# A change to a kernel

A Trainium2 kernel in raw Bass. Each change is traced through the code before it is run; then its result is given, and at the end why.

## The inputs

From the reference program:

~~~python
D_MODEL = 1024
BATCH = 1
SEQ = 256
DEPTH = 2
N_A_LAYERS = DEPTH // 2
N_B_LAYERS = DEPTH - N_A_LAYERS
MLSTM_HEADS = 4
MLSTM_INNER = 2 * D_MODEL
MLSTM_HEAD_DIM = MLSTM_INNER // MLSTM_HEADS
CONV_WIDTH = 4
MLSTM_CHUNK = 128
ATTN_HEADS = 16
ATTN_HEAD_DIM = D_MODEL // ATTN_HEADS
MOBA_BLOCK = 256
MOBA_TOPK = 3
MOBA_QCHUNK = 32
N_EXPERTS = 16
N_GROUPS = 4
EXPERTS_PER_GROUP = N_EXPERTS // N_GROUPS
MOE_TOPK = 2
D_FF_EXPERT = 512
MOE_ROW_BLOCK = 256
DEEPNORM_ALPHA = (2.0 * DEPTH) ** 0.25
DEEPNORM_BETA = (8.0 * DEPTH) ** -0.25
LN_EPS = 1e-5
N_MOD_PER_LAYER = 6
D_FF = 2816
FFN_RESID = 0.5
EPS = 1e-6
GM_WIDTH = 512
GM_GROUPS = 4
GM_GROUP_DIM = GM_WIDTH // GM_GROUPS
GM_CHUNK = 128
MLA_HEADS = 8
MLA_Q_RANK = 384
MLA_KV_RANK = 256
MLA_NOPE = 64
MLA_ROPE = 32
MLA_QK_DIM = MLA_NOPE + MLA_ROPE
MLA_V = 64
MLA_WIDTH = MLA_HEADS * MLA_V
ROPE_THETA = 10000.0
Q_BLOCK = 128
SSD_HEADS = 8
SSD_HEAD_DIM = 64
SSD_INNER = SSD_HEADS * SSD_HEAD_DIM
SSD_GROUPS = 2
def setup_inputs(seed=0):
    out = dict(first_inputs(seed))
    for name, value in second_inputs(seed + 1).items():
        if name != "x":
            out[name + "_2"] = value
    return out
def setup_inputs(seed=0):
    import zlib
    import numpy as np
    out = dict(_drawn_inputs(seed))
    spreads = {}
    factors = {'a_gn_g': 8.0,
     'a_skip': 8.0,
     'gm_v_norm_2': 7.39,
     'mla_q_norm_2': 8.0,
     'mla_kv_norm_2': 5.56,
     'mla_q_gain_2': 8.0,
     'mla_k_gain_2': 8.0,
     'ssd_conv_b_2': 3.019}
    for name, (base, spread) in spreads.items():
        noise = np.random.default_rng([zlib.crc32(name.encode()), seed]).standard_normal(out[name].shape)
        drawn = base * np.exp(spread * noise) if base else spread * noise
        out[name] = __import__('jax').numpy.asarray(drawn.astype(out[name].dtype))
    for name, factor in factors.items():
        out[name] = (out[name] * factor).astype(out[name].dtype)
    return out
~~~

## The kernel

This version passes the check below. Parts that the changes do not touch are left out, as marked.

~~~python
from contextlib import ExitStack
import numpy as np
import concourse.bass as bass
from concourse import mybir
F32 = mybir.dt.float32
F32R = mybir.dt.float32r
I32 = mybir.dt.int32
ALU = mybir.AluOpType
ACT = mybir.ActivationFunctionType
AX = mybir.AxisListType
P = 128
T = 256
TT = T // P
D = 1024
DC = D // P
# ... lines 16 to 27 left out
AH = 16
AD = D // AH
NE = 16
NGRP = 4
# ... lines 32 to 44 left out
SH = 8
# ... lines 46 to 55 left out
WSLOTS = 4
WCOLS = DC * (512 + SH)
ADA_FIRST = 4
ADA_UNITS = (DEPTH * 6 + 2) * D // 512
ADA_MID = 3 * D * 2 // 512
# ... lines 61 to 63 left out
ADA_NORM = {"ln00": [ADA_UNITS - 2, ADA_UNITS - 1, ADA_MID + 4, ADA_MID + 5],
# ... lines 65 to 69 left out
PAIR_UNITS = 6
# ... lines 71 to 89 left out
class Signal:
    def __init__(self, sem):
        self.sem, self.seen = sem, {}
    def upto(self, who, n=1):
        self.seen[who] = self.seen.get(who, 0) + n
        return self.seen[who]
def build(nc, A, out):
    ctx = ExitStack()
    with ctx:
        def sb(name, shape, dt=F32):
            return ctx.enter_context(nc.sbuf_tensor(name, shape, dt))
        def sem(name):
# ... lines 102 to 111 stand in the diff
            pass
        x_hi = sb("x_hi", [P, DC, T])
        with nc.sbuf_tensor("ada_parts", [P, DC * T], F32) as ada_parts:
            pass
        x_lo = sb("x_lo", [P, DC, T])
        with nc.sbuf_tensor("SQ", [P, DC, T], F32) as SQ:
            pass
        sq_lo = sb("sq_lo", [P, DC, T])
# ... lines 120 to 125 left out
        with nc.sbuf_tensor("S_pair", [P, TT, T], F32) as S_pair:
            pass
        neg_st = sb("neg_st", [P, TT, T])
        gap("behind_s", LINES - 64)
        neg_qk = sb("neg_qk", [P, TT, T])
        alibi = sb("alibi", [P, TT, T])
        slot_no = sb("slot_no", [P, SLOTS])
# ... lines 133 to 139 stand in the diff
        gainb = sb("gainb", [P, 2, DEPTH, QK])
        wr = sb("wr", [P, DC, NE])
        wif = H[:, 0:4, :].rearrange("p k t -> p (k t)").rearrange("p (k n) -> p k n", k=DIC)
        bif = sb("bif", [NH, 2])
        brb = sb("brb", [P, NE])
        dtb = sb("dtb", [P, DEPTH, SH])
        alb = sb("alb", [P, DEPTH, SH])
        dsk = sb("dsk", [P, DEPTH, SI // P])
        posi = sb("posi", [P, TT], I32)
# ... lines 149 to 156 stand in the diff
        nrm = sb("nrm", [P, 2, T])
        sm = sb("sm", [P, 540])
        cT = sb("cT", [P, DC])
        with nc.sbuf_tensor("arena", [P, 18904], F32) as arena:
            pass
        with ExitStack() as overlay:
            def part(name, shape):
                return overlay.enter_context(nc.sbuf_tensor(name, shape, F32))
            part("before_y", [P, 5232])
            y_hi, y_lo = (part(name, [P, 4, T]) for name in ("y_hi", "y_lo"))
            part("before_w", [P, 8320 - 7280])
            wt_merge = [part(name, [P, WBUFS, DC * P]) for name in ("wm_hi", "wm_lo")]
        with ExitStack() as overlay:
            part("before_slots", [P, 5728])
            slots4 = part("slots4", [P, TT, 4, SLOTS])[:, :, :, :]
        with ExitStack() as overlay:
            wt_mix = [part(name, [P, 2, DC * P]) for name in ("wx_hi", "wx_lo")]
# ... lines 174 to 179 stand in the diff
        gap("behind_w_lo", LINES - 16)
        h_split = sb("h_split", [P, DC, 2, T])
# ... lines 182 to 188 left out
        def ysum(m):
            return yacc[m // 2][:, (m % 2) * T:(m % 2 + 1) * T]
        def view(off, *shape, parts=P):
            n = int(np.prod(shape))
            v = arena[0:parts, off:off + n]
            if len(shape) == 2:
                return v.rearrange("p (a b) -> p a b", a=shape[0])
            if len(shape) == 3:
                return v.rearrange("p (a b c) -> p a b c", a=shape[0], b=shape[1])
            return v
# ... lines 199 to 213 left out
        w_landed = [sem(f"w_landed{i}") for i in range(WSLOTS)]
# ... lines 215 to 229 left out
        h_ready = Signal(sem("h_ready"))
        h2_ready = Signal(sem("h2_ready"))
# ... lines 232 to 268 left out
        w_hi_ready, w_lo_ready = ([sem(f"{name}_{part}_ready") for name in ("gate", "up", "down")]
# ... lines 270 to 272 left out
        y1_summed = sem("y1_summed")
        sum_done = sem("sum_done")
        part_scattered = sem("part_scattered")
        normed = Signal(sem("normed"))
# ... lines 277 to 286 left out
        flagged = sem("flagged")
        scattered = sem("scattered")
# ... lines 289 to 294 stand in the diff
        prob_ready = Signal(sem("prob_ready"))
        rope_in = Signal(sem("rope_in"))
# ... lines 297 to 320 left out
        def bank_of(name):
            return bank[uses[name] % 4]
        def full(name):
            k = uses[name]
            return bank_full[k % 4], k // 4 + 1
# ... lines 326 to 331 left out
        def moe_slot(l, n):
# ... lines 333 to 337 left out
            return (wring[:, (moe_first[l][0] + j - MOE_AHEAD) % WSLOTS, 0:size],)
# ... lines 339 to 342 left out
            j = n % MOE_SLOTS
            return moe_landed[j], 16 * len(moe_slot(l, n)) * (l * len(range(j, PAIRS * PAIR_UNITS, MOE_SLOTS)) + n // MOE_SLOTS + 1)
# ... lines 345 to 350 stand in the diff
            if k == 2:
                o = m * 2 * cols
                return wring[:, tags.index(tag) % WSLOTS, o:o + 2 * cols].rearrange("p (k n) -> p k n", k=2)
            return wring[:, tags.index(tag) % WSLOTS, 0:k * cols].rearrange("p (k n) -> p k n", k=k)[:, :, m * P:(m + 1) * P]
        def part_tile(lo, phase, q):
            k, cols = split[phase][1][q][2:4]
            n = cols if k == 2 else P
            w = (wt_w_in if phase == "w_in" else wt_mix if "mix" in phase else wt_merge)[lo]
# ... lines 359 to 408 left out
        gbc = view(8192, NE, T)
        gT = view(12288, T, parts=NE)
        sg_o, sgw_o, hid_o = (view(12544 + 256 * i, T) for i in range(3))
        gate_t, mask_t, number_t, gate_o = (
            sm[:, a:a + TT * NE].rearrange("p (n m) -> p n m", n=TT) for a in (0, 304, 336, 200))
# ... lines 414 to 420 stand in the diff
        yA, yB, yC = (view(1024 * i, 4, T) for i in range(3))
        zs = view(10368, 4, T)
# ... lines 423 to 456 left out
        def _(pe):
            mm = nc.tensor.matmul
            def fill(name):
                k = len(uses)
                uses[name] = k
                if k >= 4:
                    pe.wait_ge(bank_drained[k % 4], k // 4)
                return bank[k % 4]
            def filled(name, ins):
                ins.then_inc(bank_full[uses[name] % 4], 1)
            def weights(tag, wait=True):
                u = len(tags)
                tags.append(tag)
                freed.append(None)
                if wait:
                    pe.wait_ge(w_landed[u % WSLOTS], 48 * (u // WSLOTS + 1))
                return wring[:, u % WSLOTS, :]
            def used_by(name):
                freed[-1] = full(name)
            def product(name, w, rhs, fresh=None, part=P):
                b = fill(name)
                n = w.shape[1]
                for k in range(n):
                    if fresh is not None:
                        pe.wait_ge(fresh.sem, fresh.upto("pe"))
                    last = mm(b[0:part, 0:T], w[:, k, :], rhs[:, k, :], start=(k == 0), stop=(k == n - 1))
                filled(name, last)
            def part_product(phase, q, hi, lo, fresh=False):
# ... lines 485 to 487 left out
                for i, (w, x) in enumerate(((0, hi), (1, hi), (0, lo))):
# ... lines 489 to 491 left out
                    for k in range(n):
                        if fresh and i != 1:
                            ready = x_lo_ready if i else x_hi_ready
# ... lines 495 to 498 left out
            def out_product(l, q, hf, m):
# ... lines 500 to 502 left out
                w_hi, w_lo = (part_tile(lo, phase, q) for lo in range(2))
                for a in range(2):
# ... lines 505 to 508 left out
                    for i in range(TT):
                        for n, (x, w) in enumerate(((x_hi, w_hi), (x_hi, w_lo), (x_lo, w_hi))):
                            last = mm(yacc[2 * hf + i][:, :], x[:, k, i * P:(i + 1) * P].bitcast(F32R),
                                      w[:, a, :].bitcast(F32R), start=(k == n == 0), stop=(k == DC - 1 and n == 2),
                                      skip_group_check=True)
# ... lines 514 to 540 left out
            def ada_unit(n):
# ... lines 542 to 550 left out
                for k in range(DC):
                    g = 32 * (k % 4)
                    last = mm(b[g:g + 32, :], cT[:, k:k + 1].broadcast_to([P, 32]), w[:, k, :], start=(k < 4), stop=(k >= DC - 4),
                              skip_group_check=True)
# ... lines 555 to 685 left out
            def layer_norm(tag):
                units = ADA_NORM.get(tag, [])
                if tag == "ln01":
                    ada_unit(units[0])
                column_sums(f"{tag}.mean", X, DC, sum_ready)
                if tag == "ln00":
                    ada_unit(units[0])
                elif tag == "ln01":
                    ada_turn(units[0])
                    ada_unit(units[1])
                column_sums(f"{tag}.var", SQ, DC, squared)
                if tag == "ln00":
                    ada_unit(units[1])
                    ada_turn(units[0])
                elif tag == "ln01":
                    ada_unit(units[2])
                    ada_turn(units[1])
                elif tag == "ln10":
                    ada_unit(units[0])
# ... lines 705 to 729 left out
            def swiglu(tag):
# ... lines 731 to 733 left out
                def up(i, j, fresh=False):
                    for g in range(2):
# ... lines 736 to 740 left out
                        def whole(c, start, stop):
                            return mm(b[:, :], r(w_hi[:, j % 2, g, c * HB:(c + 1) * HB]),
                                      r(h_split[:, c, :, :].rearrange("p a t -> p (a t)")), start=start, stop=stop,
                                      skip_group_check=True)
# ... lines 745 to 841 left out
            def moe(l):
                def gather(q):
                    def tile(k, n, part):
                        b = bank_of(f"moe{l}.xg{q}.{k // 2}")
                        for i in range(TT):
                            last = mm(b[:, (k % 2) * T:(k % 2 + 1) * T], part[:, i, k, :].bitcast(F32R),
                                      slots4[:, i, :, :].rearrange("p e s -> p (e s)").bitcast(F32R),
                                      start=(k % 2 == n == i == 0), stop=(k % 2 == n == 1 and i == TT - 1),
                                      skip_group_check=True)
# ... lines 851 to 886 left out
                def unit(p, n, k):
# ... lines 888 to 899 left out
                def scatter(p):
                    for step in ("S", "d0", "d1"):
                        pe.wait_ge(*drained(f"moe{l}.{step}{p}"))
                    for m in range(DC):
                        if p == PAIRS - 1 and m and m % 2 == 0:
                            last.then_inc(part_scattered, 1)
                        for n, part in enumerate((ye_hi, ye_lo)):
                            last = mm(ysum(m), part[:, m * P:(m + 1) * P].bitcast(F32R), S_e[p % 2].bitcast(F32R),
                                      start=(p == n == 0 and m % 2 == 0), stop=(p == PAIRS - 1 and n == 1 and m % 2 == 1),
                                      skip_group_check=True)
# ... lines 910 to 943 left out
            def general(l, last_uses):
# ... lines 945 to 957 left out
                with pe.Fori(0, NE * (FE // HB)) as i:
# ... lines 959 to 965 left out
                    for m in range(DC):
                        last = mm(ysum(m), wring[:, 2, m * P:(m + 1) * P], hid_o, start=False, stop=False,
                                  skip_group_check=True)
                    last.then_inc(over_down[l], 1)
            def attention(tag, heads, q_of, k_of, v_of, before=None, after=None):
                def scores(h):
                    if before:
                        before(h)
                    b = fill(f"{tag}.s{h}")
                    mm(b[:, 0:P], q_of(h)[:, 0:P], k_of(h)[:, 0:P], start=True, stop=True)
                    filled(f"{tag}.s{h}", mm(b[:, T:2 * T], q_of(h)[:, P:T], k_of(h), start=True, stop=True))
                def turn(h):
                    pe.wait_ge(prob_ready.sem, prob_ready.upto("pe"))
                    b = fill(f"{tag}.p{h}")
                    E = Es[h % 3]
                    nc.tensor.transpose(b[:, 0:P], E[:, 0, 0:P], ident[:, :])
                    nc.tensor.transpose(b[:, P:T], E[:, 1, 0:P], ident[:, :])
                    filled(f"{tag}.p{h}", nc.tensor.transpose(b[:, T + P:2 * T], E[:, 1, P:T], ident[:, :]))
                def values(h):
                    pe.wait_ge(*drained(f"{tag}.p{h}"))
                    b = fill(f"{tag}.o{h}") if h % 2 == 0 else bank_of(f"{tag}.o{h - 1}")
                    r = 64 * (h % 2)
                    mm(b[r:r + 64, 0:T], v_of(h, 0), PTs[h % 2][:, 0, :], start=True, stop=False)
                    last = mm(b[r:r + 64, P:T], v_of(h, 1), PTs[h % 2][:, 1, P:T], start=False, stop=True)
                    if h % 2:
                        filled(f"{tag}.o{h - 1}", last)
                for it in range(heads + 3):
                    if it < heads:
                        scores(it)
                    if 2 <= it < heads + 2:
                        turn(it - 2)
                    if it >= 3:
                        values(it - 3)
                    if after:
# ... lines 1000 to 1014 stand in the diff
                    ada_turn(ADA_NORM["ln01"][2 + n])
                unit = {}
                for n in range(2):
                    for name in ("bk", "bq", "bo"):
# ... lines 1019 to 1041 stand in the diff
                        freed[unit[f"bo{c // 4}"]] = y1_summed, (DC // 2) * (c + 1)
                def before(h):
                    if h % 2 == 0:
                        pe.wait_ge(*drained(f"bk{h // 2}"))
                        pe.wait_ge(*drained(f"bq{h // 2}"))
                def after(it):
                    if it == 2:
                        for n in range(2):
                            for i in range(TT):
                                pe.wait_ge(*drained(f"bv{n}.{i}"))
                    if it % 2 == 0 and it // 2 + 1 < DC:
                        project(it // 2 + 1)
                    if it % 2 and it >= 5:
                        out_sum((it - 5) // 2)
# ... lines 1056 to 1069 left out
            for l in range(DEPTH):
# ... lines 1071 to 1076 left out
                def unit(tag, k, n):
# ... lines 1078 to 1084 left out
                weights(f"{t}cq", wait=False)
# ... lines 1086 to 1094 left out
                weights(f"{t}xbc0", wait=False)
# ... lines 1096 to 1227 left out
        def _(act):
            f = nc.scalar.activation
            def evac(name, dst, src=None, func=ACT.Copy, last=True, **kw):
                act.wait_ge(*full(name))
                ins = f(dst, bank_of(name)[0:dst.shape[0], 0:T] if src is None else src, func, **kw)
                if last:
                    ins.then_inc(drain_sem(name), 1)
# ... lines 1235 to 1246 left out
            def ada(n):
                evac(f"ada{n}", adar[n % 2], bank_of(f"ada{n}")[:, :])
# ... lines 1249 to 1290 left out
            for h in range(NH):
# ... lines 1292 to 1316 left out
                f(W[:, 1, P:T], W[:, 1, P:T], ACT.Exp, bias=ucol[:, NH + h:NH + h + 1]).then_inc(wexp_ready.sem, 1)
# ... lines 1318 to 1320 left out
            def squares(fresh, moved=None):
                for k in range(DC):
                    if moved is None:
                        act.wait_ge(fresh.sem, fresh.upto("act"))
                    else:
                        act.wait_ge(*drained(f"{moved}{k}"))
                    f(SQ[:, k, :], X[:, k, :], ACT.Square).then_inc(squared.sem, 1)
            def ada_turned(a, i):
# ... lines 1329 to 1334 stand in the diff
                    ada(units[0])
                squares(centered)
                if tag == "ln00":
                    ada(units[0])
                elif tag == "ln01":
# ... lines 1340 to 1345 stand in the diff
                        offset = lnv[:, 2 * n + 1, k:k + 1] if dst is not X else vec("ln_b", (2 * DEPTH - 1) * DC + k)
                        if dst is X:
                            f(h_split[:, k, 0, :].bitcast(F32R), X[:, k, :], ACT.Identity, scale=vec("ffn1", k),
                              bias=lnv[:, 0, k:k + 1]).then_inc(h_hi_ready.sem, 1)
                        f(dst[:, k, :], dst[:, k, :], ACT.Identity, bias=offset).then_inc(ready.sem, 1)
# ... lines 1351 to 1359 stand in the diff
                if phase % 3 == 1:
                    f(x_std[:, 0:1], eps_rms[:, :], ACT.Sqrt)
# ... lines 1362 to 1367 left out
                f(x_std, x_ss, ACT.Sqrt, scale=1.0 / D, bias=eps_rms[:, :]).then_inc(std_ready.sem, 1)
            def scale_rows():
                act.wait_ge(rows_scaled.sem, rows_scaled.upto("act"))
                f(row_scale, yacc[0][:, 0:T], ACT.Copy).then_inc(rbc_ready.sem, 1)
            def routing(l):
                act.wait_ge(*drained(f"logT{l}"))
                f(sm[:, 32:64], sm[:, 32:64], ACT.Exp).then_inc(router_exp.sem, 1)
                for n in range(2 * TT):
                    half, i = divmod(n, TT)
                    act.wait_ge(tok_turned, 2 * TT * l + n + 1)
                    f(tok_hi[:, i, :, half * (P // 2):(half + 1) * (P // 2)].bitcast(F32R),
                      yacc[n][:, :].rearrange("p (c k) -> p k c", k=DC), ACT.Copy).then_inc(tok_split, 1)
# ... lines 1380 to 1390 left out
            def moe(l):
# ... lines 1392 to 1396 left out
                for p in range(PAIRS):
# ... lines 1398 to 1404 left out
                    for n in range(2):
                        name = f"moe{l}.d{n}{p}"
                        act.wait_ge(*full(name))
                        f(ye_hi[:, n * 512:(n + 1) * 512].bitcast(F32R), bank_of(name)[:, :], ACT.Copy).then_inc(ye_ready, 1)
                with act.If(flag > 0):
                    act.wait_ge(over_filled[l], 1)
                    f(gT, bank[0][0:NE, 0:T], ACT.Copy).then_inc(over_moved[l], 1)
# ... lines 1412 to 1419 left out
            def swiglu(tag, n, gain, l, phase, ahead=False):
                k0, d0, u0 = uses[f"{tag}.0"], n * STEPS, tags.index(f"{tag}.0")
                def high(i, j, part):
                    u = u0 + j
                    act.wait_ge(w_landed[u % WSLOTS], i * 48 + 48 * (u // WSLOTS + 1))
                    f(w_hi[:, j % 2, part, :].bitcast(F32R), wring[:, u % WSLOTS, part * DC * HB:(part + 1) * DC * HB],
                      ACT.Copy).then_inc(w_hi_ready[part], 1)
                def step(i, j, ahead=2):
                    first = isinstance(i, int) and i == j == 0
                    for g in range(2):
# ... lines 1430 to 1433 left out
                        f(right[:, g, :], bank[k % 4][:, T:2 * T], ACT.Copy).then_inc(right_ready, 1)
# ... lines 1435 to 1452 left out
                for kk in range(0 if tag == "f10" else DC // 2):
                    act.wait_ge(*full(f"{tag}.x{kk}"))
# ... lines 1455 to 1468 left out
            def attention(tag, heads, o, after=None):
                def exps(h):
                    act.wait_ge(score_ready.sem, score_ready.upto("act"))
                    S, E, c = Ss[h % 2], Es[h % 3], 64 + 8 * (h % 2)
                    f(E[:, 0, 0:P], S[:, 0, 0:P], ACT.Exp, bias=sm[:, c:c + 1], accum_out=sm[:, c + 2:c + 3])
                    f(E[:, 1, :], S[:, 1, :], ACT.Exp, bias=sm[:, c + 1:c + 2], accum_out=sm[:, c + 3:c + 4]) \
                        .then_inc(prob_exp.sem, 1)
                def turned(h):
                    name = f"{tag}.p{h}"
                    evac(name, PTs[h % 2][:, 0, :], last=False)
                    evac(name, PTs[h % 2][:, 1, P:T], bank_of(name)[:, T + P:2 * T])
                for it in range(heads + 3):
                    if it < heads:
                        exps(it)
# ... lines 1483 to 1489 stand in the diff
            routing(0)
            moe(0)
            act.wait_ge(rope_in.sem, rope_in.upto("act"))
# ... lines 1493 to 1512 stand in the diff
            swiglu("f10", 0, "ffn1", 0, 0, True)
            layer_norm("ln11", [(X, x_ready)])
            act.wait_ge(xt_turned, 4)
            act.wait_ge(h_lo_ready.sem, h_lo_ready.upto("act", DC))
            for n in range(4):
                hf, i = divmod(n, 2)
                f(Xt[:, i, hf * 512:(hf + 1) * 512], yacc[n][:, :], ACT.Copy).then_inc(xt_moved, 1)
            for l in range(DEPTH):
# ... lines 1521 to 1525 left out
                for k in range(DC):
# ... lines 1527 to 1530 left out
                    f(x_hi[:, k, :].bitcast(F32R), H[:, k, :], ACT.Copy).then_inc(x_hi_ready.sem, 1)
# ... lines 1532 to 1556 left out
                for n, src in enumerate((Qt, Kt)):
# ... lines 1558 to 1569 left out
                    f(qksq, src.rearrange("p i h d -> p (i h d)"), ACT.Square).then_inc(qkss_ready.sem, 1)
# ... lines 1571 to 1600 left out
                def decay_terms(h):
                    for i, n in ((0, P), (1, T)):
                        last = f(Mh[h % 2][:, i, 0:n], upper[:, i, 0:n], ACT.Identity, scale=da[:, i, h:h + 1],
                                 bias=minus_da[:, i, h:h + 1])
# ... lines 1605 to 1651 left out
        def _(dve):
            v = nc.vector
            tt, ts, stt = v.tensor_tensor, v.tensor_scalar, v.scalar_tensor_tensor
# ... lines 1655 to 1659 left out
            def moved(name, ins):
                ins.then_inc(drain_sem(name), 1)
# ... lines 1662 to 1670 left out
            def ada(n):
                dve.wait_ge(*full(f"adaT{n}"))
                src = bank_of(f"adaT{n}")[:, :].rearrange("p (m g c) -> p m g c", m=4, g=4)[:, :, :, 0]
                moved(f"adaT{n}", v.tensor_reduce(mods[:, 4 * n:4 * n + 4], src, AX.X, ALU.add))
# ... lines 1675 to 1800 left out
            for h in range(NH):
# ... lines 1802 to 1808 left out
                for i in range(TT):
                    dve.wait_ge(*full(f"v{h}.{i}"))
# ... lines 1811 to 1815 left out
                dve.wait_ge(*full(f"mbc{h}"))
# ... lines 1817 to 1820 left out
                dve.wait_ge(*full(f"mS{h}"))
# ... lines 1822 to 1830 left out
            def layer_norm(tag, layer, s, outs=(), between=None):
# ... lines 1832 to 1845 left out
                for m in range(DC):
                    if s == 0 and layer == 0:
                        dve.wait_ge(y0_summed, (NH - 1) * (DC // 2) + m // 2 + 1)
                    elif s == 0:
                        dve.wait_ge(y1_summed, (DC - 1) * (DC // 2) + m // 2 + 1)
# ... lines 1851 to 1856 left out
                dve.wait_ge(*full(f"{tag}.mean"))
                moved(f"{tag}.mean", ts(nrm[:, 1, :], bank_of(f"{tag}.mean")[:, 0:T], -1.0 / D, None, ALU.mult))
                dve.wait_ge(*drained(f"{tag}.mean"))
                for m in range(DC):
                    tt(X[:, m, :], X[:, m, :], nrm[:, 1, :], ALU.add).then_inc(centered.sem, 1)
# ... lines 1862 to 1864 left out
                link(v.reciprocal(nrm[:, 0, :], nrm[:, 0, :]))
                if not outs:
                    for m in range(DC):
                        stt(X[:, m, :], X[:, m, :], g[:, m:m + 1], nrm[:, 0, :], ALU.mult, ALU.mult).then_inc(normed.sem, 1)
# ... lines 1869 to 1878 stand in the diff
                        last = stt(X[:, m, :], X[:, m, :], lnv[:, 4, m:m + 1], nrm[:, 0, :], ALU.mult, ALU.mult)
                    link(last)
                    for m in range(DC):
                        last = ts(X[:, m, :], X[:, m, :], lnv[:, 5, m:m + 1], None, ALU.add)
# ... lines 1883 to 1889 left out
            def tokens_low(l, n):
# ... lines 1891 to 1893 left out
                tt(tok_lo[:, i, :, half_row].bitcast(F32R), yacc[n][:, :].rearrange("p (c k) -> p k c", k=DC),
                   tok_hi[:, i, :, half_row], ALU.subtract).then_inc(tok_lowered, 1)
            def routing(l):
# ... lines 1897 to 1900 left out
                dve.wait_ge(*full(f"logits{l}"))
                moved(f"logits{l}", v.tensor_copy(nrm[0:NE, 1, :], bank_of(f"logits{l}")[0:NE, 0:T]))
                dve.wait_ge(*full(f"logT{l}"))
# ... lines 1904 to 2006 left out
            def swiglu(tag, n, gain, l, ahead):
                k0, d0, u0 = uses[f"{tag}.0"], n * STEPS, tags.index(f"{tag}.0")
                def low(i, j, part):
                    dve.wait_ge(w_hi_ready[part], i * BODY + (d0 + j + 1))
                    tt(w_lo[:, j % 2, part, :].bitcast(F32R),
                       wring[:, (u0 + j) % WSLOTS, part * DC * HB:(part + 1) * DC * HB], w_hi[:, j % 2, part, :],
                       ALU.subtract).then_inc(w_lo_ready[part], 1)
                def step(i, j, ahead=2):
# ... lines 2015 to 2045 left out
                if tag == "f10":
                    for k in range(DC):
                        dve.wait_ge(h_hi_ready.sem, h_hi_ready.upto("dve"))
                        dve.wait_ge(x_ready.sem, x_ready.upto("dve"))
                        stt(h_split[:, k, 1, :].bitcast(F32R), X[:, k, :], vec(gain, l * DC + k), h_split[:, k, 0, :],
                            ALU.mult, ALU.subtract).then_inc(h_lo_ready.sem, 1)
# ... lines 2052 to 2061 left out
                for j in range(2 if tag == "f10" else early, 2):
                    for part in range(2):
                        low(0, j, part)
                low(0, 0, 2)
                turns, rest = swiglu_turns(STEPS)
                for j in range(BODY):
                    step(0, j)
                with dve.Fori(1, turns) as i:
                    for j in range(BODY):
# ... lines 2071 to 2077 stand in the diff
                def scores(h):
                    name, c, S = f"{tag}.s{h}", 64 + 8 * (h % 2), Ss[h % 2]
                    dve.wait_ge(*full(name))
                    b = bank_of(name)
                    score(h, S[:, 0, 0:P], b[:, 0:P], 0, P)
                    moved(name, score(h, S[:, 1, :], b[:, T:2 * T], 1, T))
                    dve.wait_ge(*drained(name))
                    link(v.tensor_reduce(sm[:, c + 4:c + 6], S, AX.X, ALU.max))
                    ts(sm[:, c:c + 2], sm[:, c + 4:c + 6], -1.0, None, ALU.mult).then_inc(score_ready.sem, 1)
                def normed(h):
                    c, E = 64 + 8 * (h % 2), Es[h % 3]
                    dve.wait_ge(prob_exp.sem, prob_exp.upto("dve"))
# ... lines 2090 to 2099 stand in the diff
                c1 = 6.28125
                c2 = float(np.float32(np.round((two_pi - c1) * 2.0 ** 22) / 2.0 ** 22))
                c3 = float(np.float32(two_pi - c1 - c2))
                magic = 1.5 * 2.0 ** 23
# ... lines 2104 to 2130 left out
                residual()
                norm_ada("ln00")
                rotary_angles()
# ... lines 2134 to 2141 stand in the diff
            def later():
                residual()
                norm_ada("ln10")
# ... lines 2145 to 2148 left out
            def half_step(n):
# ... lines 2150 to 2152 left out
                for y in range(4):
# ... lines 2154 to 2159 left out
                    stt(x, yacc[y][:, :], 0.5, x, ALU.mult, ALU.add).then_inc(xt_ready, 1)
            layer_norm("ln11", 1, 1, between=lambda: ffn_weights(0))
            for l in range(DEPTH):
# ... lines 2163 to 2165 left out
                for k in range(DC):
                    kk, a = divmod(k, 2)
                    name = f"mx{l}.x{kk}"
                    dve.wait_ge(*full(name))
# ... lines 2170 to 2186 left out
                for name, src, n, gain, r in (("cq", cq, 3, "qn", 0), ("ckv", ckv, 2, "kvn", 1)):
                    dve.wait_ge(*drained(f"{t}{name}ms"))
# ... lines 2189 to 2196 left out
                dve.wait_ge(*full(f"{t}dt"))
# ... lines 2198 to 2332 left out
        def _(sp):
# ... lines 2334 to 2339 left out
            def load(tag, *pieces):
# ... lines 2341 to 2345 left out
                for n, (src, k) in enumerate(pieces):
                    cols = src.shape[1]
# ... lines 2348 to 2351 left out
            def ada(n):
                load(f"ada{n}", (A["w_ada"][:, n * 512:(n + 1) * 512], DC))
            def swiglu(tag, sources):
                u0, d0 = nxt[0], freed[nxt[0]][1] - 1
                assert tags[u0] == f"{tag}.0"
                def step(i, j):
# ... lines 2358 to 2376 left out
            def moe(l, units):
# ... lines 2378 to 2380 left out
                for p in range(PAIRS):
# ... lines 2382 to 2384 left out
                    for m in range(PAIR_UNITS):
# ... lines 2386 to 2394 left out
                        src, e = mats[n % PAIR_UNITS // 2], 2 * (n // PAIR_UNITS) + n % 2
# ... lines 2396 to 2421 left out
            def ffn(w_in, w_out):
                def sources(i, j):
                    def cols(o):
# ... lines 2425 to 2475 left out
            for n in range(2):
                cols = slice(n * 512, (n + 1) * 512)
# ... lines 2478 to 2512 left out
        def _(pool):
# ... lines 2514 to 2540 left out
            g.affine_select(out=neg_st[:, :, :], in_=neg_st[:, :, :], compare_op=ALU.is_ge, fill=NEG, **c_less_r)
            g.affine_select(out=neg_qk[:, :, :], in_=neg_qk[:, :, :], compare_op=ALU.is_ge, fill=NEG, **r_less_c)
# ... lines 2543 to 2548 stand in the diff
                for q in range(len(tiles)):
                    pool.wait_ge(wt_hi_ready, first + q + 1)
                    g.tensor_tensor(part_tile(1, f"mix{l}", q).bitcast(F32R), raw_tile(f"mix{l}", q),
                                    part_tile(0, f"mix{l}", q), ALU.subtract).then_inc(wt_lo_ready, 1)
# ... lines 2553 to 2573 left out
~~~

## The check

Each version is built for the chip and then run in the instruction-level simulator with its race detector on. The run must end, and the outputs must be finite and agree with the reference within bounds. A version can fail by a data race, a semaphore race, a deadlock, NaN or inf, wrong values, a read of memory that it has not written, or a refusal by the build. The simulator fills memory that was never written with NaN and refuses most reads of bytes that still belong to an earlier tile. The race detector takes semaphore waits and drains, with what follows from them, as order. Queue order serves between TensorE's matmuls and transposes, except in the row-tile case below; on another engine it does not order a compute instruction's write after an earlier compute instruction's read, whatever the distance. It also counts as data races, when nothing orders them, two engines on one PSUM bank and 32-partition quadrant, reads included; two matmuls from different row tiles of one tiling mode into one bank and quadrant; and two Pool instructions in which different Q7 cores both read or both write the same 16 partitions, the cores being counted from each operand's start partition. A wait on an engine's compute instruction covers its earlier compute instructions. Most reads of SBUF or PSUM bytes last written under another tensor's name are refused, padding included.

## Change 1, to the kernel above

~~~diff
--- before.py
+++ after.py
@@ -102,10 +102,14 @@
             return ctx.enter_context(nc.semaphore(name))
         def gap(name, n):
             sb(name, [P, n])
+        with nc.sbuf_tensor("wring_lo", [P, WSLOTS, WCOLS], F32) as wring_lo:
+            pass
         wring = sb("wring", [P, WSLOTS, WCOLS])
         with nc.sbuf_tensor("Xt", [P, TT, D], F32) as Xt:
             pass
         X = sb("X", [P, DC, T])
+        with nc.sbuf_tensor("hq_lo", [P, DC, T], F32) as hq_lo:
+            pass
         H = sb("H", [P, DC, T])
         gap("before_x_hi", 80)
         with nc.sbuf_tensor("H2", [P, DC, T], F32) as H2:
@@ -133,7 +137,11 @@
         over_flag = sb("over_flag", [1, DEPTH], I32)
         mods = sb("mods", [P, 112])
         lnv = sb("lnv", [P, 6, DC])
+        rank4 = sb("rank4", [P, NGRP])
+        rank16 = sb("rank16", [P, NE])
         with nc.sbuf_tensor("expert_half", [P, D * FE // P // 2], F32) as expert_half:
+            pass
+        with nc.sbuf_tensor("bvo_hi", [P, 2, D], F32) as bvo_hi:
             pass
         gmw = sb("gmw", [P, DEPTH, GMG, P])
         bsb = sb("bsb", [P, DEPTH, GMG, P])
@@ -149,8 +157,6 @@
         posf = sb("posf", [P, TT])
         invf = sb("invf", [P, HR])
         trig = sb("trig", [P, 2, TT, HR])
-        rank4 = sb("rank4", [P, NGRP])
-        rank16 = sb("rank16", [P, NE])
         eps_ln = sb("eps_ln", [P, 1])
         eps_rms = sb("eps_rms", [P, 1])
         one_c = sb("one_c", [P, 1])
@@ -174,6 +180,13 @@
         with ExitStack() as overlay:
             part("before_w_in", [P, 12416])
             wt_w_in = [part(name, [P, WBUFS, DC * P]) for name in ("wi_hi", "wi_lo")]
+        with ExitStack() as overlay:
+            part("before_oa", [P, 6160])
+            oa_hi = part("oa_hi", [P, DC, T])
+            part("before_hq", [P, 8304 - 8208])
+            hq_hi = part("hq_hi", [P, DC, T])
+            part("before_bkq", [P, 10624 - 10352])
+            bkq_hi = part("bkq_hi", [P, 4, DC * P])
         w_hi = sb("w_hi", [P, 2, 3, DC * HB])
         gap("before_w_lo", 16)
         w_lo = sb("w_lo", [P, 2, 3, DC * HB])
@@ -289,6 +302,9 @@
         over_landed, over_filled, over_moved, over_up, over_silu, over_scaled, over_hid, over_down = (
             [sem(f"over_{what}{l}") for l in range(DEPTH)]
             for what in ("landed", "filled", "moved", "up", "silu", "scaled", "hid", "down"))
+        bw_hi_ready, bw_lo_ready, bv_used = sem("bw_hi_ready"), sem("bw_lo_ready"), sem("bv_used")
+        hk_lo_ready, hq_lo_ready = Signal(sem("hk_lo_ready")), Signal(sem("hq_lo_ready"))
+        oa_hi_ready = Signal(sem("oa_hi_ready"))
         down_done = Signal(sem("down_done"))
         score_ready = Signal(sem("score_ready"))
         prob_exp = Signal(sem("prob_exp"))
@@ -345,6 +361,30 @@
         def moe_unit_used(l, n):
             p, m = divmod(n, PAIR_UNITS)
             return full(f"moe{l}.{('g', 'u', 'd1')[m // 2]}{p}")
+        bw_tiles = [("bv", k) for k in range(2 * DC)]
+        for m in range(3):
+            bw_tiles += [("bk", m), ("bq", m)]
+        for c, ms in enumerate(((3,), (4, 5), (6,), (7,))):
+            bw_tiles += [("bo", c)]
+            for m in ms:
+                bw_tiles += [("bk", m), ("bq", m)]
+        bw_tiles += [("bo", c) for c in range(4, DC)]
+        def bw_count(name, i):
+            return bw_tiles.index((name, i)) + 1
+        def bw_raw(ring, name, i):
+            n, c = divmod(i, DC if name == "bv" else 4)
+            w = ring[:, tags.index(f"{name}{n}") % WSLOTS, :]
+            if name == "bv":
+                return w[:, c * 512:(c + 1) * 512]
+            if name == "bo":
+                return w[:, c * D:(c + 1) * D]
+            return w[:, 0:DC * 512].rearrange("p (k n) -> p k n", k=DC)[:, :, c * P:(c + 1) * P]
+        def bw_hi(name, i):
+            if name == "bv":
+                return bvo_hi[:, i // 2 % 2, i % 2 * 512:(i % 2 + 1) * 512]
+            if name == "bo":
+                return bvo_hi[:, i % 2, :]
+            return bkq_hi[:, 2 * (i % 2) + (name == "bq"), :].rearrange("p (k n) -> p k n", k=DC)
         split = {}
         def raw_tile(phase, q):
             _, tag, k, cols, m = split[phase][1][q]
@@ -414,7 +454,8 @@
         qa = view(0, DC, T)
         ka = view(2048, DC, T)
         va = view(4096, TT, D)
-        oa = view(6144, DC, T)
+        hk_hi, hk_lo, oa_lo = sq_lo, x_hi, x_lo
+        AHEAD_O = 4
         Es = [view(15320 + 512 * i, TT, T) for i in range(3)]
         Ss = [view(16856 + 512 * i, TT, T) for i in range(2)]
         PTs = [view(17880 + 512 * i, TT, T) for i in range(2)]
@@ -1000,15 +1041,25 @@
                         after(it)
             def moba():
                 for n in range(2):
-                    w = weights(f"bv{n}")[:, 0:DC * 512].rearrange("p (k n) -> p k n", k=DC)
-                    for i in range(TT):
-                        b = fill(f"bv{n}.{i}")
-                        for k in range(DC):
-                            if n == i == 0:
-                                pe.wait_ge(h2_ready.sem, h2_ready.upto("pe"))
-                            last = mm(b[:, :], H2[:, k, i * P:(i + 1) * P], w[:, k, :],
-                                      start=(k == 0), stop=(k == DC - 1))
-                        filled(f"bv{n}.{i}", last)
+                    weights(f"bv{n}", wait=False)
+                    b = [fill(f"bv{n}.{i}") for i in range(TT)]
+                    for k in range(DC):
+                        w_hi, w_lo = bw_hi("bv", DC * n + k), bw_raw(wring_lo, "bv", DC * n + k)
+                        pe.wait_ge(bw_hi_ready, bw_count("bv", DC * n + k))
+                        if n == 0:
+                            pe.wait_ge(h2_ready.sem, h2_ready.upto("pe"))
+                        for step, (x, w) in enumerate(((hk_hi, w_hi), (hk_hi, w_lo), (hk_lo, w_hi))):
+                            if step == 1:
+                                pe.wait_ge(bw_lo_ready, bw_count("bv", DC * n + k))
+                            if step == 2 and n == 0:
+                                pe.wait_ge(hk_lo_ready.sem, hk_lo_ready.upto("pe"))
+                            for i in range(TT):
+                                last = mm(b[i][:, :], x[:, k, i * P:(i + 1) * P].bitcast(F32R), w.bitcast(F32R),
+                                          start=(k == step == 0), stop=(k == DC - 1 and step == 2), skip_group_check=True)
+                                if k == DC - 1 and step == 2:
+                                    filled(f"bv{n}.{i}", last)
+                        if k < DC - 1:
+                            last.then_inc(bv_used, 1)
                     used_by(f"bv{n}.{TT - 1}")
                     if n == 0:
                         ada_unit(ADA_NORM["ln01"][3])
@@ -1019,23 +1070,34 @@
                         unit[f"{name}{n}"] = len(tags)
                         tags.append(f"{name}{n}")
                         freed.append(None)
-                def landed(tag, k, cols):
-                    u = unit[tag]
-                    pe.wait_ge(w_landed[u % WSLOTS], 48 * (u // WSLOTS + 1))
-                    return wring[:, u % WSLOTS, 0:k * cols].rearrange("p (k n) -> p k n", k=k)
                 def project(m):
                     n, c = divmod(m, 4)
-                    for name, src, fresh in (("bk", H2, None), ("bq", H, h_ready if m == 0 else None)):
-                        w = landed(f"{name}{n}", DC, 512)
-                        product(f"{name}{m}", w[:, :, c * P:(c + 1) * P], src, fresh)
+                    for name, hi, lo in (("bk", hk_hi, hk_lo), ("bq", hq_hi, hq_lo)):
+                        b = fill(f"{name}{m}")
+                        w_hi, w_lo = bw_hi(name, m), bw_raw(wring_lo, name, m)
+                        pe.wait_ge(bw_hi_ready, bw_count(name, m))
+                        for step, (w, x) in enumerate(((w_hi, hi), (w_hi, lo), (w_lo, hi))):
+                            if step == 2:
+                                pe.wait_ge(bw_lo_ready, bw_count(name, m))
+                            for k in range(DC):
+                                if m == 0 and name == "bq" and step < 2:
+                                    ready = (h_ready, hq_lo_ready)[step]
+                                    pe.wait_ge(ready.sem, ready.upto("pe"))
+                                last = mm(b[:, 0:T], w[:, k, :].bitcast(F32R), x[:, k, :].bitcast(F32R),
+                                          start=(k == step == 0), stop=(k == DC - 1 and step == 2))
+                        filled(f"{name}{m}", last)
                         if c == 3:
                             freed[unit[f"{name}{n}"]] = full(f"{name}{m}")
                 def out_sum(c):
-                    w = landed(f"bo{c // 4}", 4, D)
+                    w_hi, w_lo = bw_hi("bo", c), bw_raw(wring_lo, "bo", c)
+                    pe.wait_ge(bw_lo_ready, bw_count("bo", c))
                     pe.wait_ge(*drained(f"moba.o{2 * c}"))
                     for m in range(DC):
-                        last = mm(ysum(m), w[:, c % 4, m * P:(m + 1) * P], oa[:, c, :], start=(c == 0 and m % 2 == 0),
-                                  stop=(c == DC - 1 and m % 2 == 1), skip_group_check=True)
+                        for step, (w, x) in enumerate(((w_hi, oa_hi[:, c, :]), (w_lo, oa_hi[:, c, :]),
+                                                       (w_hi, oa_lo[:, c % AHEAD_O, :]))):
+                            last = mm(ysum(m), w[:, m * P:(m + 1) * P].bitcast(F32R), x.bitcast(F32R),
+                                      start=(c == step == 0 and m % 2 == 0),
+                                      stop=(c == DC - 1 and step == 2 and m % 2 == 1), skip_group_check=True)
                         if m % 2:
                             last.then_inc(y1_summed, 1)
                     if c % 4 == 3:
@@ -1329,6 +1391,22 @@
                 name = f"adaT{a}"
                 evac(name, ada_raw[i].rearrange("p (m g) -> p m g", m=4),
                      bank_of(name)[:, :].rearrange("p (m g c) -> p m g c", m=4, g=4)[:, :, :, 0])
+            def moba_high(name, i):
+                u = tags.index(f"{name}{i // (DC if name == 'bv' else 4)}")
+                act.wait_ge(w_landed[u % WSLOTS], 48 * (u // WSLOTS + 1))
+                if name == "bv" and i >= 4:
+                    n, k = divmod(i - 4, DC)
+                    if k < DC - 1:
+                        act.wait_ge(bv_used, (DC - 1) * n + k + 1)
+                    else:
+                        act.wait_ge(*full(f"bv{n}.{TT - 1}"))
+                elif name == "bo":
+                    act.wait_ge(*full(f"bv1.{TT - 1}"))
+                    if i >= 2:
+                        act.wait_ge(y1_summed, (DC // 2) * (i - 1))
+                elif name != "bv":
+                    act.wait_ge(*full(f"{name}{i - 2}" if i >= 2 else f"ada{ADA_NORM['ln01'][3]}"))
+                f(bw_hi(name, i).bitcast(F32R), bw_raw(wring, name, i), ACT.Copy).then_inc(bw_hi_ready, 1)
             def layer_norm(tag, outs):
                 units = ADA_NORM.get(tag, [])
                 if tag == "ln01":
@@ -1340,6 +1418,20 @@
                     ada_turned(units[0], 0)
                     ada(units[1])
                 evac(f"{tag}.var", nrm[:, 0, :], func=ACT.Sqrt, scale=1.0 / D, bias=eps_ln[:, :])
+                if tag == "ln01":
+                    for k in range(4):
+                        moba_high("bv", k)
+                    for n, (src, dst, ready) in enumerate(((H2, hk_hi, h2_ready), (H, hq_hi, h_ready))):
+                        if n:
+                            ada(units[2])
+                            ada_turned(units[1], 1)
+                        for k in range(DC):
+                            act.wait_ge(normed.sem, normed.upto("act"))
+                            f(dst[:, k, :].bitcast(F32R), src[:, k, :], ACT.Identity, bias=lnv[:, 2 * n + 1, k:k + 1]) \
+                                .then_inc(ready.sem, 1)
+                            if k >= 4:
+                                moba_high("bv", 4 * n + k)
+                    return
                 for n, (dst, ready) in enumerate(outs):
                     for k in range(DC):
                         act.wait_ge(normed.sem, normed.upto("act"))
@@ -1351,9 +1443,6 @@
                 if tag == "ln00":
                     ada(units[1])
                     ada_turned(units[0], 0)
-                elif tag == "ln01":
-                    ada(units[2])
-                    ada_turned(units[1], 1)
                 elif tag == "ln10":
                     ada(units[0])
             def token_scale(phase):
@@ -1483,7 +1572,13 @@
                     if 2 <= it < heads + 2:
                         turned(it - 2)
                     if it >= 4 and it % 2 == 0:
-                        evac(f"{tag}.o{it - 4}", o[:, (it - 4) // 2, :])
+                        if o is not None:
+                            evac(f"{tag}.o{it - 4}", o[:, (it - 4) // 2, :])
+                        else:
+                            name = f"{tag}.o{it - 4}"
+                            act.wait_ge(*full(name))
+                            f(oa_hi[:, (it - 4) // 2, :].bitcast(F32R), bank_of(name)[:, 0:T], ACT.Copy) \
+                                .then_inc(oa_hi_ready.sem, 1)
                     if after:
                         after(it)
             layer_norm("ln00", [(H, h_ready)])
@@ -1493,20 +1588,33 @@
             for a in range(2):
                 last = f(trig[:, a, :, :], trig[:, a, :, :], ACT.Sin)
             last.then_inc(rope_ready.sem, 1)
-            layer_norm("ln01", [(H2, h2_ready), (H, h_ready)])
+            layer_norm("ln01", [])
             for n in range(2):
                 for i in range(TT):
                     evac(f"bv{n}.{i}", va[:, i, n * 512:(n + 1) * 512], bank_of(f"bv{n}.{i}")[:, :])
                 if n == 0:
                     ada(ADA_NORM["ln01"][3])
                 ada_turned(ADA_NORM["ln01"][2 + n], 2 + n)
+                if n == 0:
+                    for name, ks in (("bv", range(DC + 4, 2 * DC)), ("bk", range(1)), ("bq", range(1)), ("bk", range(1, 2)),
+                                     ("bq", range(1, 2))):
+                        for k in ks:
+                            moba_high(name, k)
             def projected(it):
                 m = it // 2 + 1
                 if it % 2 == 0 and m < DC:
                     evac(f"bk{m}", ka[:, m, :])
                     evac(f"bq{m}", qa[:, m, :], scale=AD ** -0.5)
+                    if it >= 0 and m + 1 < DC:
+                        moba_high("bk", m + 1)
+                        if it != 4:
+                            moba_high("bq", m + 1)
+                if it == 5:
+                    moba_high("bq", 4)
+                elif it % 2:
+                    moba_high("bo", (it - 1) // 2 if it < 5 else (it - 3) // 2)
             projected(-2)
-            attention("moba", AH, oa, projected)
+            attention("moba", AH, None, projected)
             layer_norm("ln10", [(H, h_ready)])
             routing(1)
             moe(1)
@@ -1869,10 +1977,17 @@
                     normed.upto("dve", DC)
                     return
                 for n, (dst, _, _, ready) in enumerate(outs):
-                    for m in range(DC):
-                        stt(dst[:, m, :], X[:, m, :], lnv[:, 2 * n, m:m + 1], nrm[:, 0, :], ALU.mult, ALU.mult) \
-                            .then_inc(normed.sem, 1)
-                    ready.upto("dve", DC)
+                    for m in range(DC + 1):
+                        if m < DC:
+                            stt(dst[:, m, :], X[:, m, :], lnv[:, 2 * n, m:m + 1], nrm[:, 0, :], ALU.mult, ALU.mult) \
+                                .then_inc(normed.sem, 1)
+                        if tag == "ln01" and m:
+                            hi, lo, lo_ready = ((hk_hi, hk_lo, hk_lo_ready), (hq_hi, hq_lo, hq_lo_ready))[n]
+                            dve.wait_ge(ready.sem, ready.upto("dve"))
+                            stt(lo[:, m - 1, :].bitcast(F32R), dst[:, m - 1, :], lnv[:, 2 * n + 1, m - 1:m], hi[:, m - 1, :],
+                                ALU.add, ALU.subtract).then_inc(lo_ready.sem, 1)
+                    if tag != "ln01":
+                        ready.upto("dve", DC)
                 dve.wait_ge(normed.sem, normed.upto("dve", DC * len(outs)))
                 def residual():
                     for m in range(DC):
@@ -2071,7 +2186,7 @@
                         step(i, j)
                 for j in range(rest):
                     step(turns, j, min(2, rest - 1 - j))
-            def attention(tag, heads, score):
+            def attention(tag, heads, score, after=None):
                 for i in range(2):
                     last = v.memset(Ss[i][:, 0, P:T], NEG)
                 link(last)
@@ -2090,10 +2205,12 @@
                     link(v.reciprocal(sm[:, c + 6:c + 8], sm[:, c + 2:c + 4]))
                     ts(E[:, 0, 0:P], E[:, 0, 0:P], sm[:, c + 6:c + 7], None, ALU.mult)
                     ts(E[:, 1, :], E[:, 1, :], sm[:, c + 7:c + 8], None, ALU.mult).then_inc(prob_ready.sem, 1)
-                for it in range(heads + 1):
+                for it in range(heads + 5 if after else heads + 1):
                     if it < heads:
                         scores(it)
-                    if it >= 1:
+                    if after:
+                        after(it)
+                    if 1 <= it <= heads:
                         normed(it - 1)
             def rotary_angles():
                 two_pi = 2 * np.pi
@@ -2134,8 +2251,16 @@
             moe(0, later)
             kv_shift = DEPTH * 6 * DC
             layer_norm("ln01", 0, 1, [(H2, kv_shift, kv_shift + DC, h2_ready), (H, *modulation(1, 0), h_ready)])()
+            def out_low(it):
+                c, odd = divmod(it - 5, 2)
+                if c >= 0 and not odd:
+                    dve.wait_ge(oa_hi_ready.sem, oa_hi_ready.upto("dve"))
+                    if c >= AHEAD_O:
+                        dve.wait_ge(y1_summed, (DC // 2) * (c - AHEAD_O + 1))
+                    name = f"moba.o{2 * c}"
+                    moved(name, tt(oa_lo[:, c % AHEAD_O, :].bitcast(F32R), bank_of(name)[:, 0:T], oa_hi[:, c, :], ALU.subtract))
             attention("moba", AH, lambda h, dst, b, i, n: stt(dst, alibi[:, i, 0:n], 2.0 ** (-8.0 * (h + 1) / AH), b,
-                                                              ALU.mult, ALU.add))
+                                                              ALU.mult, ALU.add), out_low)
             norm_ada("ln01")
             residual = layer_norm("ln10", 1, 0, [(H, *modulation(1, 1), h_ready)])
             routing(1)
@@ -2543,6 +2668,10 @@
             g.affine_select(out=alibi[:, :, :], in_=alibi[:, :, :], compare_op=ALU.is_ge, fill=NEG, **r_less_c)
             g.iota(slot_no[:, :], pattern=[[1, SLOTS]], base=1, channel_multiplier=0,
                    allow_small_or_imprecise_dtypes=True).then_inc(consts_made, 1)
+            for n, (name, i) in enumerate(bw_tiles):
+                pool.wait_ge(bw_hi_ready, n + 1)
+                g.tensor_tensor(bw_raw(wring_lo, name, i).bitcast(F32R), bw_raw(wring, name, i), bw_hi(name, i),
+                                ALU.subtract).then_inc(bw_lo_ready, 1)
             for l in range(DEPTH):
                 first, tiles = split[f"mix{l}"]
                 pool.wait_ge(down_done.sem, (2 * l + 1) * STEPS - 1)
~~~

### Trace

1. Hunks in order.
- SBUF overlays: `wring_lo` at the bytes of `wring`, `hq_lo` at those of `H`; `rank4`/`rank16` moved; `bvo_hi` [P,2,1024] at the bytes of `expert_half`; `oa_hi`, `hq_hi`, `bkq_hi` inside the arena.
- Semaphores `bw_hi_ready`, `bw_lo_ready`, `bv_used`, `hk_lo_ready`, `hq_lo_ready`, `oa_hi_ready`.
- `bw_tiles` and its helpers fix one tile order. `hk_hi, hk_lo, oa_lo = sq_lo, x_hi, x_lo`.
- TensorE `moba`: three-product forms for bv, bk/bq and bo.
- ScalarE: `moba_high`, an ln01 branch, attention `o` None, `projected`.
- VectorE: low halves in ln01, `attention(..., after)`, `out_low`.
- Pool: one subtract per tile, in place over the ring.

2. Overlays. A `with ...: pass` tensor releases its bytes to the next one, so `wring_lo` equals `wring`. Pool reads `bw_raw(wring, ...)`, writes `bw_raw(wring_lo, ...)` behind `pool.wait_ge(bw_hi_ready, n + 1)`; TensorE reads `wring_lo` behind `bw_lo_ready`. ScalarE's read of the raw tile precedes its increment. Pool operands are all SBUF. `hk_lo` (x_hi) lies over H2, and `hq_lo` over H; VectorE rewrites column m-1 only after `dve.wait_ge(ready.sem, ...)`, that is, after ScalarE has read it. The names match at each read. `hk_hi` lies over SQ; ScalarE writes it after evacuating `ln01.var`, whose matmuls were the last readers of SQ. `bvo_hi` spans 2048 columns, as does `expert_half` (1024*512/128/2). Closed for the printed lines. Whether `ada_raw` shares columns with `oa_lo` depends on lines left out.

3. Arena extents: `va` ends at 6144, oa_hi is 6160..8208, hq_hi 8304..10352, bkq_hi 10624..14720, and Es begins at 15320. No overlap.

4. Does ScalarE's tile order match `bw_tiles`? The list is bv0..15, bk0,bq0,bk1,bq1,bk2,bq2, bo0,bk3,bq3, bo1,bk4,bq4,bk5,bq5, bo2,bk6,bq6, bo3,bk7,bq7, bo4..7. ScalarE: ln01 makes bv0..11, and the block after n=0 makes bv12..15, bk0,bq0,bk1,bq1. Trip 0: bk2,bq2; 1: bo0; 2: bk3,bq3; 3: bo1; 4: bk4; 5: bq4; 6: bk5,bq5; 7: bo2; 8: bk6,bq6; 9: bo3; 10: bk7,bq7; 11, 13, 15, 17: bo4..7. Equal.

5. Can the bv stage block? `bv4` waits `bv_used` 1, given after TensorE's k=0, which needs bv0 high and low and `hk_lo_ready` 1; VectorE gives that in trip m=1. `bv11` has n=0, k=7, so it waits for full bv0.1, which needs bv0..7, all made. `bv12` waits `bv_used` 8 = 7+1, given by k=0 of n=1. Before that TensorE fills bv1.0, four uses after bv0.0, if the uses are bv0.0, bv0.1, ada, adaT; ScalarE has evacuated bv0.0 by then. No block. The two bv groups sit in separate banks, so each `start` clears only its own bank.

6. bo buffers: bo2 (ScalarE trip 7) waits `y1_summed` 4, from out_sum(0) at TensorE trip 5. That is earlier, if out_sum(0) runs.

7. Who drains the output bank? Formerly ScalarE's `evac(f"{tag}.o{it - 4}", ...)` incremented `drain_sem` in its trip 4. Now the None branch only does `.then_inc(oa_hi_ready.sem, 1)`. The drain increment moves to VectorE's `moved(name, tt(oa_lo...))`, in `out_low`, with `c, odd = divmod(it - 5, 2)`: o0 is drained in VectorE trip 5. Does any TensorE fill need it before then?

8. Fills rotate over four banks: `if k >= 4: pe.wait_ge(bank_drained[k % 4], k // 4)`. TensorE's fills by trip:
- trip 0: s0, then project(1): bk1, bq1
- trip 1: s1
- trip 2: s2, p0, bk2, bq2
- trip 3: s3, p1, o0
- trip 4: s4, p2, (values(1) reuses o0's bank by `bank_of`), then project(3): bk3, bq3
- trip 5: s5, ...

If o0 is use k, then s4 is k+1, p2 k+2, bk3 k+3 and bq3 k+4. So `fill("bq3")` waits for `bank_drained[k % 4] >= k // 4 + 1`, the drain of o0.

9. Is that drain reachable? VectorE's trip is `if it < heads: scores(it)`, then `if after: after(it)`, then `normed(it - 1)`. In trip 4, `divmod(-1, 2)` gives c = -1 and nothing is done. In trip 5, `scores(5)` comes first, with `dve.wait_ge(*full("moba.s5"))`. s5 is filled by `scores(5)` in TensorE's trip 5, after project(3) of trip 4. TensorE's matmuls follow program order, and a wait in its stream stops what is behind it. So TensorE waits at bq3 for VectorE's o0 drain, VectorE waits at s5 for TensorE, and nothing between can be skipped.

10. Could another increment satisfy the wait? All four banks take counts only from the drains of their own uses. The use before o0 in that bank is k-4, bk2, already included in k//4. The next use in that bank is bq3 itself. Nor can ScalarE help: in trip 4 it copies o0's high part, then waits for full bk3 (which arrives), makes no high tile until bq3 is evacuated, and waits there too. The cycle is closed. The old code escaped because ScalarE drained o0 in trip 4, after values(1) filled it and with no need of s5.

11. Remaining places. VectorE's range is heads + 5 = 21; c = 7 falls at trip 19, so all eight lows are covered. `oa_lo` has four slots guarded by `y1_summed` 4*(c-3). ScalarE and VectorE both read o0's bank, but VectorE waits on `oa_hi_ready`, so there is no bank collision. None of this is reached beyond trip 4.

12. Forecast: everything before attention trip 4 appears ordered. At TensorE's fill of bq3 the run stops in a cycle that holds on every schedule: bq3 needs o0's drain, the drain comes after VectorE's s5 wait, and s5 comes after bq3. A hang is expected first.

Verdict before the run: it deadlocks (chance of passing: 4 in 100).

### Result

The version deadlocked.

~~~text
DeadlockException: Deadlock detected!
simulate(): machine quiescent with 30 timeline(s) still parked — deadlock:
  core 0 I-12497: parked on SemWait { wait: SyncWait { sync_type: semaphore, id: 114, ant_name: Some("bank_full2"), wait_mode: sem_ge_imm, wait_value: Some(64), wait_reg: None }, receive_overhead_ns: 8 }
  core 0 I-16000: parked on SemWait { wait: SyncWait { sync_type: semaphore, id: 115, ant_name: Some("bank_full3"), wait_mode: sem_ge_imm, wait_value: Some(64), wait_reg: None }, receive_overhead_ns: 7 }
  core 0 I-19275: parked on SemWait { wait: SyncWait { sync_type: semaphore, id: 114, ant_name: Some("bank_full2"), wait_mode: sem_ge_imm, wait_value: Some(64), wait_reg: None }, receive_overhead_ns: 0 }
[cut]
~~~

## Trying a fix

Steps 8 to 10 found it. With `o0` as use 250, `bq3` is 254 and `s5` 255, so `bank_full2` and `bank_full3` at 64 are likely ScalarE's and VectorE's waits. The message is cut. Repair: `out_low` must drain `o0` in trip 4, ending at trip 18.

~~~diff
--- before.py
+++ after.py
@@ -2206,5 +2206,5 @@
                     ts(E[:, 0, 0:P], E[:, 0, 0:P], sm[:, c + 6:c + 7], None, ALU.mult)
                     ts(E[:, 1, :], E[:, 1, :], sm[:, c + 7:c + 8], None, ALU.mult).then_inc(prob_ready.sem, 1)
-                for it in range(heads + 5 if after else heads + 1):
+                for it in range(heads + 3 if after else heads + 1):
                     if it < heads:
                         scores(it)
@@ -2253,5 +2253,5 @@
             layer_norm("ln01", 0, 1, [(H2, kv_shift, kv_shift + DC, h2_ready), (H, *modulation(1, 0), h_ready)])()
             def out_low(it):
-                c, odd = divmod(it - 5, 2)
+                c, odd = divmod(it - 4, 2)
                 if c >= 0 and not odd:
                     dve.wait_ge(oa_hi_ready.sem, oa_hi_ready.upto("dve"))
~~~

VectorE now drains o0 after scores(4). ScalarE's high copy needs only scores(4), p2 and values(1), none of which waits on bq3 or s5. The same holds for later pairs, and c = 7 falls in trip 18, so range heads + 3 asks for no ninth count. The risk is a hidden second fault: oa_lo against ada_raw in left-out lines, or numerical bounds. The drain order itself looks closed. Chance of passing: 80 in 100.

The patched version passed the check.

The run confirms that the stop is gone and that no second fault lay behind it in the checker; the patched version was not run on a chip. The patch cures the fault: `o0` is drained before `scores(5)`, with no added wait. All overlays and the whole three-product form stay. The new range, `heads + 3`, was not tested apart from the new offset, but it belongs to it: with `it - 4` and `heads + 5`, trip 20 would give c = 8, while c = 7 is the last output. The use numbers 250 to 255 rest on fills in left-out lines and were fitted to the message; the distances between them follow from the printed code. The message shows two waits on `bank_full2` at 64. The second fits the reload of the slot of `bq0`, for `freed[unit[f"{name}{n}"]] = full(f"{name}{m}")` names the same count. TensorE's own wait on `bank_drained` is not in the printed part. No other printed place needs mending.

## Why change 1 failed

The rule is in `fill`: `pe.wait_ge(bank_drained[k % 4], k // 4)` lets no bank be filled again before its last use is drained. So whoever drains a bank must be able to reach that drain without anything that TensorE issues behind the wait of the next fill, that fill's own product included. The old `evac` kept to this: ScalarE drained the output bank in its trip 4 and did not need s5.

The cycle lies in the code's own semaphore waits, so a chip would hang too (not run).

The trace in hindsight. The forecast was right, and steps 8 and 9 decided it. Step 2 left the columns of `ada_raw` open because its lines are left out, and step 5 assumed which uses lie between bv0.0 and bv1.0. The pass of the patched version settles that the bv stage does not block and, since it keeps the overlays, clears the `ada_raw` doubt in the checker.

To carry over. When a bank's drain moves to another engine, count the uses to the next fill of that bank, and check that nothing the new drainer waits for first, in its own loop order, depends, directly or through another engine, on that fill or on anything TensorE issues behind it.
